# A change to a kernel

A Trainium2 kernel in raw Bass. Each change is traced through the code before it is run; then its result is given, and at the end why.

## The inputs

From the reference program:

~~~python
D_MODEL = 1024
BATCH = 1
SEQ = 1024
DEPTH = 2
GRID_W = 64
CTX_LEN = 256
N_EVEN = (DEPTH + 1) // 2
N_ODD = DEPTH // 2
D_FF = -(-(8 * D_MODEL) // (3 * 256)) * 256
NORM_EPS = 1e-6
D_HY = D_MODEL // 2
HY_ORDER = 2
HY_SHORT = 3
HY_EMB = 33
HY_BANDS = (HY_EMB - 1) // 2
HY_FILTER_ORDER = 64
HY_FAST_DECAY = 0.3
HY_SLOW_DECAY = 1.5
HY_TARGET = 1e-2
MLA_HEADS = 8
MLA_NOPE = 64
MLA_ROPE = 32
MLA_V = 64
MLA_Q_RANK = 384
MLA_KV_RANK = 256
MLA_SCALE = (MLA_NOPE + MLA_ROPE) ** -0.5
ROPE_AXIS = MLA_ROPE // 2
ROPE_BASE = 10000.0
Q_BLOCK = 128
EVEN_IN = (HY_ORDER + 1) * D_HY + MLA_Q_RANK + MLA_KV_RANK + MLA_ROPE
EVEN_MIX = D_HY + MLA_HEADS * MLA_V
D_RNN = 1280
RG_BLOCKS = 10
RG_BW = D_RNN // RG_BLOCKS
RG_CONV = 4
RG_C = 8.0
kernel_name = 'hybrid_hyena_mla_rglru_flow_block'
~~~

The reference program's inputs, by name, type and shape:

~~~text
x: float32 [1, 1024, 1024]
c: float32 [1, 1024]
ctx: float32 [1, 256, 1024]
c_ctx: float32 [1024]
ada_w: float32 [2, 1024, 6144]
ada_b: float32 [2, 6144]
norm1_g: float32 [2, 1024]
norm2_g: float32 [2, 1024]
ffn_w_in: float32 [2, 1024, 5632]
ffn_w_out: float32 [2, 2816, 1024]
ev_w_in: float32 [1, 1024, 2208]
hy_short_w: float32 [1, 3, 1536]
hy_short_b: float32 [1, 1536]
hy_w1: float32 [1, 33, 64]
hy_b1: float32 [1, 64]
hy_w2: float32 [1, 64, 64]
hy_b2: float32 [1, 64]
hy_w3: float32 [1, 64, 1024]
hy_freq: float32 [1, 64]
hy_bias: float32 [1, 2, 512]
mla_q_norm_g: float32 [1, 384]
mla_w_uq: float32 [1, 384, 768]
mla_kv_norm_g: float32 [1, 256]
mla_w_ukv: float32 [1, 256, 1024]
mla_qk_g_q: float32 [1, 96]
mla_qk_g_k: float32 [1, 96]
ev_w_out: float32 [1, 1024, 1024]
rg_w_in: float32 [1, 1024, 2560]
rg_conv_w: float32 [1, 4, 1280]
rg_conv_b: float32 [1, 1280]
rg_w_a: float32 [1, 2, 10, 128, 128]
rg_b_a: float32 [1, 2, 1280]
rg_w_x: float32 [1, 2, 10, 128, 128]
rg_b_x: float32 [1, 2, 1280]
rg_lambda: float32 [1, 2, 1280]
rg_w_out: float32 [1, 1280, 1024]
~~~

## The kernel

This version passes the check below. Parts that the changes do not touch are left out, as marked.

~~~python
import math
from contextlib import ExitStack, contextmanager
import numpy as np
import concourse.bass as bass
from concourse import mybir
F32 = mybir.dt.float32
F32R = mybir.dt.float32r
ACT = mybir.ActivationFunctionType
ALU = mybir.AluOpType
AX_X = mybir.AxisListType.X
P = 128
D = 1024
KT = D // P
LAT, CTX = 1024, 256
T = LAT + CTX
# ... lines 16 to 28 left out
D_RNN = 1280
RT = D_RNN // P
# ... lines 31 to 33 left out
BANK = 512
# ... lines 35 to 51 left out
SS0 = 2000
# ... lines 53 to 57 left out
R0 = H0 + 2 * KT * T
# ... lines 59 to 73 left out
        self.name, self.pairs, self.uses = name, pairs, uses
# ... lines 75 to 83 left out
    _p.w0, _p.a0, _p.last = _w, _a, _p is PHASES[-1]
# ... lines 85 to 100 left out
        before = self.n
# ... lines 102 to 114 left out
class Kernel:
    def __init__(self, nc, ctx, dram):
        self.nc, self.ctx, self.d, self.placed, self.past = nc, ctx, dram, {}, []
        self.bank = ctx.enter_context(nc.psum_tensor("bank", [P, 8, BANK], F32))
        self.acc = [self.bank[:, 3 * s:3 * s + 3, :].rearrange("p b n -> p (b n)") for s in range(2)]
        self.w = [self.at(f"w_raw{s}", W0 + s * WS, [P, WS]) for s in range(2)]
        self.w_hi = [self.at(f"w_hi{s}", S0 + 2 * s * WS, [P, WS], F32R) for s in range(2)]
        self.w_lo = [self.at(f"w_lo{s}", S0 + (2 * s + 1) * WS, [P, WS], F32R) for s in range(2)]
# ... lines 123 to 133 left out
        self.w_full = [self.sem(f"weights_landed{s}") for s in range(2)]
        self.split_hi = [self.sem(f"weights_hi{s}") for s in range(2)]
        self.split_lo = [self.sem(f"weights_lo{s}") for s in range(2)]
        self.half_done, self.hi_ready = self.sem("half_done"), self.sem("hi_ready")
        self.acc_full = [self.sem(f"sums_ready{s}") for s in range(2)]
        self.acc_free = [self.sem(f"sums_read{s}") for s in range(2)]
# ... lines 140 to 166 left out
        CH = D_HY // 2
# ... lines 168 to 178 left out
    def at(self, name, word, shape, dt=F32):
        key = (word, tuple(shape), str(dt))
        if key not in self.placed:
            self.placed[key] = self.nc.alloc_sbuf_tensor_at(name, shape, dt, offset=BASE + 4 * word)
        return self.placed[key]
# ... lines 184 to 196 left out
def load_pair(k, e, p):
    for s in range(2):
        e.dma_start(k.w[s][:, :], k.d["weights"][p, s]).then_inc(k.w_full[s], 16)
def load_next(k, e, p):
    for s in range(2):
        e.wait_ge(k.split_lo[s], p + 1)
        e.dma_start(k.w[s][:, :], k.d["weights"][p + 1, s]).then_inc(k.w_full[s], 16)
# ... lines 204 to 206 left out
def full(use):
    return use + 2
def split_hi(k, e, s, pair, sem, count):
    e.wait_ge(k.w_full[s], pair * 16 + 16)
    e.wait_ge(sem, count)
    e.activation(k.w_hi[s][:, :], k.w[s][:, :], ACT.Copy).then_inc(k.split_hi[s], 1)
def split_lo(k, e, s, pair):
    e.wait_ge(k.split_hi[s], pair + 1)
    e.tensor_tensor(k.w_lo[s][:, :], k.w[s][:, :], k.w_hi[s][:, :].bitcast(F32), ALU.subtract
                    ).then_inc(k.split_lo[s], 1)
def product(k, e, s, out, kt, rhs, tokens, at=0, stride=P, first=True, last=True, ready=None, base=0):
    for kk in range(kt):
        if ready:
            e.wait_ge(ready, base + kk + 1)
        hi, lo = rhs(kk)
        c1 = at + kk * stride
        passes = ((k.w_hi[s], hi), (k.w_hi[s], lo), (k.w_lo[s], hi))
        for n, (w, x) in enumerate(passes):
            for c, m in CHUNKS[tokens]:
                mm = e.matmul(out[:, c:c + m], w[:, c1:c1 + P], x[:, c:c + m],
                              start=(first and kk == 0 and n == 0), stop=(last and kk == kt - 1 and n == 2))
    return mm
FIRST_ORDER = [(kk, s) for kk in range(KT - 2) for s in range(2)] + [(kk, s) for s in range(2) for kk in (KT - 2, KT - 1)]
def first_pair(k, e, pair, use, rhs, tokens, base):
    for s in range(2):
        e.wait_ge(k.split_lo[s], pair + 1)
        e.wait_ge(k.acc_free[s], use + 1)
    for kk, s in FIRST_ORDER:
        if s == 0:
            e.wait_ge(k.hi_ready, base + kk + 1)
        hi, lo = rhs(kk)
        c1 = kk * P
        passes = ((k.w_hi[s], hi), (k.w_lo[s], hi), (k.w_hi[s], lo))
        for n, (w, x) in enumerate(passes):
            if s == 0 and n == 2:
                e.wait_ge(k.h_ready, base + kk + 1)
# ... lines 243 to 245 left out
        if kk == KT - 1:
            mm.then_inc(k.acc_full[s], 1)
def item(k, e, s, pair, use, rhs, tokens, ready=None, base=0):
    e.wait_ge(k.split_lo[s], pair + 1)
    e.wait_ge(k.acc_free[s], use + 1)
    product(k, e, s, k.acc[s], KT, rhs, tokens, ready=ready, base=base).then_inc(k.acc_full[s], 1)
NORM_TILES = [NT, NT, NT, LAT // P]
SPARE_FIRST, SPARE_AHEAD, SPARE_BEHIND = 36, 20, 10
def spare(k, e, count, bank=0):
    for _ in range(count):
        e.matmul(k.bank[:, bank, 0:P], k.ones[:, :], k.ident[:, :], start=True, stop=True)
def spare_ahead(k, e, ph):
    e.wait_ge(k.acc_free[0], ph.a0 + ph.uses + 1)
    spare(k, e, SPARE_AHEAD)
class Norm:
# ... lines 261 to 299 left out
    def apply(self, k, e):
        def low(kk):
            e.wait_ge(k.hi_ready, self.h_base + kk + 1)
            for who, a, b in self.people:
                ins = e.scalar_tensor_tensor(
                    out=k.h_lo[:, kk, a:b], in0=self.xr[:, kk % 2, a:b], scalar=k.coef_b(self.n, who, kk),
                    in1=k.h_hi[:, kk, a:b].bitcast(F32), op0=ALU.add, op1=ALU.subtract)
            ins.then_inc(k.h_ready, 1)
# ... lines 308 to 367 left out
        for half in range(2):
# ... lines 369 to 391 left out
        part = k.mods[:, :].rearrange("p (m w) -> p m w", w=2)[:, 0:ADA_FIRST, :]
# ... lines 393 to 407 left out
        for who, first, count in ((0, 0, LATE), (1, LATE, BOTH)):
# ... lines 409 to 411 left out
        for n, who, at in ((2, 0, 0), (2, 1, 0), (3, 0, 24)):
# ... lines 413 to 480 left out
def prologue(k):
# ... lines 482 to 507 left out
    with nc.Block() as block:
# ... lines 509 to 529 left out
        def _(e):
            for s in range(2):
                e.sem_inc(k.acc_free[s], 1)
                e.sem_inc(k.acc_full[s], 1)
# ... lines 534 to 631 left out
        def _(e):
# ... lines 633 to 638 left out
            e.sem_inc(k.sq_ready, KT)
            e.sem_inc(k.ss_done, KT)
    k.sqs += KT
FILTER_PASSES = [(order, half) for order in range(2) for half in range(2)]
# ... lines 643 to 653 left out
        at = [(b, kk) for kk in range(4, KT)] + [(b + 1, kk) for kk in (3, 4)]
        for m in range(tiles):
            events[at[m]].append(("tile", p, m))
        at = [(b + 2, kk) for kk in range(2, KT)] + [(b + 3, kk) for kk in (1, 2, 3)]
# ... lines 658 to 661 left out
def even_in(k):
# ... lines 663 to 667 left out
    CH = D_HY // 2
# ... lines 669 to 679 left out
    centre, done, steps_sem, stored = k.sem("tap1"), k.sem("conv3_done"), k.sem("conv3_steps"), k.sem("u_stored")
# ... lines 681 to 683 left out
    w0, a0 = ph.w0, ph.a0
# ... lines 685 to 688 left out
    TILES = [(t + c * NT // 2, min(2, NT // 2 - t)) for t in range(0, NT // 2, 2) for c in range(2)]
# ... lines 690 to 702 left out
    with nc.Block() as block:
# ... lines 704 to 717 left out
        def _(e):
            def filter_inputs(p):
                order, half = FILTER_PASSES[p]
                cols = slice(order * D_HY + half * CH, order * D_HY + (half + 1) * CH)
                e.dma_start(win[:, :, :], d["window"][:, :, half * CH:(half + 1) * CH]).then_inc(pass_landed, 16)
# ... lines 723 to 725 left out
            e.sem_inc(uc_free, 2)
# ... lines 727 to 729 left out
            for i in range(CONV):
                e.wait_ge(done, i + 1)
                e.dma_start(d["u"][i], uc[:, i % 2, :]).then_inc(stored, 16)
                e.wait_ge(stored, 16 * (i + 1))
                e.sem_inc(uc_free, 1)
# ... lines 735 to 740 left out
        def _(e):
            def tile(i):
                s, pair = i % 2, i // 2
                e.wait_ge(k.split_lo[s], w0 + pair + 1)
                e.wait_ge(k.acc_free[s], a0 + pair + 1)
                for kk in range(KT):
                    hi, lo = k.rhs_h(kk)
# ... lines 748 to 751 left out
                    if kk == KT - 1:
                        mm.then_inc(k.acc_full[s], 1)
# ... lines 754 to 764 left out
            def filter_tile(p, m):
                first, count = TILES[m]
# ... lines 767 to 793 left out
        def _(e):
            def copy_spectrum(p, g):
                order, half = FILTER_PASSES[p]
# ... lines 797 to 808 left out
            for i in range(ITEMS):
                s, pair = i % 2, i // 2
# ... lines 811 to 814 left out
                e.wait_ge(k.acc_full[s], full(a0 + pair))
# ... lines 816 to 819 left out
                elif i < CONV + LT:
# ... lines 821 to 825 left out
                    e.activation(lat[:, i - CONV, :], k.acc[s][:, 0:T], ACT.Copy).then_inc(k.acc_free[s], 1)
                else:
                    e.activation(rope[0:ROPE, :], k.acc[s][0:ROPE, 0:T], ACT.Copy).then_inc(k.acc_free[s], 1)
# ... lines 829 to 837 left out
        def _(e):
            steps = Steps(e, steps_sem)
            def weigh(p, m):
                first, count = TILES[m]
# ... lines 842 to 845 left out
            def butterflies(p):
# ... lines 847 to 855 left out
                e.sem_inc(xh_ready, 1)
                butterfly_lat(e, steps, hw[:, 0:M_LAT], xh, spec[:, 0:10])
                e.sem_inc(xh_ready, 1)
            def row_sums(n):
# ... lines 860 to 868 left out
                e.sem_inc(early_used, 1)
            norm.apply(k, e)
            for i in range(ITEMS):
                s, pair = i % 2, i // 2
                if pair + 1 < ph.pairs:
                    split_lo(k, e, s, w0 + pair + 1)
                if i < CONV:
                    e.wait_ge(centre, i + 1)
                    n = 0
                    for a, b in ((0, LAT), (LAT, T)):
                        for tap, lo, hi, sh in ((0, a + 1, b, -1), (2, a, b - 1, 1)):
# ... lines 880 to 885 left out
                            else:
                                ins.then_inc(k.acc_free[s], 1)
                    e.wait_ge(k.acc_free[s], a0 + pair + 2)
                    e.sem_inc(done, 1)
# ... lines 890 to 929 left out
def latents(k):
# ... lines 931 to 941 left out
    at = R0 + 8000
# ... lines 943 to 952 left out
    kr_full, kr_sq, kr_ms, kr_sd, kr_read, eps_set = (k.stage_sem("m_kr_" + n) for n in ("full", "sq", "ms", "sd", "read", "eps"))
# ... lines 954 to 974 left out
    with nc.Block() as block:
# ... lines 976 to 1036 left out
        def _(e):
# ... lines 1038 to 1047 left out
            def high(t):
                cols = slice(t * P, (t + 1) * P)
                e.activation(lat_hi[:, 0:LT, cols], lat[:, :, cols], ACT.Copy).then_inc(hi_done, 1)
# ... lines 1051 to 1085 left out
        def _(e):
            steps = Steps(e, steps_sem)
            def low(t):
                cols = slice(t * P, (t + 1) * P)
                e.wait_ge(hi_done, t + 1)
                e.tensor_tensor(lat_lo[:, 0:LT, cols], lat[:, :, cols], lat_hi[:, 0:LT, cols].bitcast(F32), ALU.subtract
                                ).then_inc(lo_done, 1)
# ... lines 1093 to 1108 left out
            e.sem_inc(kr_read, 1)
# ... lines 1110 to 1148 left out
def attention(k):
# ... lines 1150 to 1155 left out
    acc = k.at("a_psum", R0 + 5120, [P, 2, 2, BANK])
# ... lines 1157 to 1209 left out
    with nc.Block() as block:
# ... lines 1211 to 1220 left out
        def _(e):
            def high(h):
                if h >= 2:
                    e.wait_ge(slot_full, unit_slot[(h - 1) * UNITS - 1] + 1)
                e.tensor_copy(k_hi[h % 2][0:QD, :], kT[0:QD, h, :]).then_inc(hi_ready, 1)
                e.tensor_copy(q_hi[h % 2][0:QD, :], qT[0:QD, h, :]).then_inc(hi_ready, 1)
# ... lines 1227 to 1477 left out
def out_pass(k, e, s, kk, w, x, first=False, last=False, chunks=CHUNKS[T]):
    for c, m in chunks:
        mm = e.matmul(k.acc[s][:, c:c + m], w[s][:, kk * P:(kk + 1) * P], x[kk][:, c:c + m], start=first, stop=last)
    return mm
def out_ahead(k, e, yr_read, sums):
    ph = PH["ev_out"]
    for s in range(2):
        e.wait_ge(k.split_hi[s], ph.w0 + 1)
        e.wait_ge(k.acc_free[s], ph.a0 + 1)
# ... lines 1487 to 1490 left out
    for s in range(2):
        e.wait_ge(k.split_lo[s], ph.w0 + 1)
# ... lines 1493 to 1499 left out
def turn_pair(k, e, order, h, m, bank):
    CH = D_HY // 2
# ... lines 1502 to 1511 left out
def turn_early(k, e, n, maxima, count):
    if n < 3:
        e.wait_ge(k.hy_v_in, 16)
        e.wait_ge(maxima, count)
# ... lines 1516 to 1530 left out
def turn_sums(k, e, h, n, bank, minus):
    CH = D_HY // 2
# ... lines 1533 to 1570 left out
def first_butterfly(k, e, steps, h):
    e.wait_ge(k.zt_read, 4 * h + 4)
    butterfly_lat(e, steps, k.hy_zt[0][h], k.hy_xh[0][h], k.hy_bt[0][h])
    e.sem_inc(k.xh_ready, 1)
def hyena(k):
    nc, d = k.nc, k.d
    CH = D_HY // 2
# ... lines 1578 to 1600 left out
    minus, minus_ready = k.at("h_minus", SS0 + 4 * CH, [P, P]), k.stage_sem("y_minus")
# ... lines 1602 to 1617 left out
    with nc.Block() as block:
# ... lines 1619 to 1752 left out
        def _(e):
# ... lines 1754 to 1758 left out
            def product_terms(order, part, h, pos):
# ... lines 1760 to 1763 left out
                hr, hi = (table[:, 2 * pos + n, h * CH:(h + 1) * CH] for n in range(2))
# ... lines 1765 to 1773 left out
                e.tensor_tensor(t[:, 0, 1, :], z2[:, 0, :], hi, ALU.mult).then_inc(sp_read, 1)
# ... lines 1775 to 1827 left out
            def gated(order, part, h, src):
                t0, n = (0, LAT) if part == "lat" else (LAT, CTX)
                count = 4 * order + (h + 1 if part == "lat" else h + 3)
# ... lines 1831 to 1834 left out
                e.wait_ge(z_ready, count)
            def late_butterfly(h):
                e.wait_ge(zt_read, TURNS + SUM_PAIRS * (h + 1))
                butterfly_of_sums(e, steps, zt[1][h], xh[1][h], k.hy_bt[1][h])
                e.sem_inc(xh_ready, 1)
            for order in range(2):
# ... lines 1841 to 1846 left out
                for h in range(2):
                    e.wait_ge(zt_read, TURNS + LATE_TURNS + 1 + h if order else 9 + h)
                    butterfly_ctx(e, steps, zt_c[h], xh_c[h])
                    e.sem_inc(xh_ready, 1)
# ... lines 1851 to 1862 left out
                if order:
                    for s in range(2):
                        split_lo(k, e, s, PH["ev_out"].w0)
# ... lines 1866 to 1888 left out
def add_branch(k, e, s, m, gate, old, tokens):
    for n, (a, b) in enumerate(((0, LAT), (LAT, T))[:1 + (tokens > LAT)]):
        ins = e.scalar_tensor_tensor(out=k.x[:, m, a:b], in0=k.acc[s][:, a:b], scalar=gate(m, n),
                                     in1=old[:, m, a:b], op0=ALU.mult, op1=ALU.add)
    ins.then_inc(k.acc_free[s], 1)
def square_tile(k, e, s, m, use, base, sq, tokens):
    e.wait_ge(k.acc_free[s], use + 2)
    e.wait_ge(k.ss_done, base + m - 1)
    e.activation(sq[:, s, 0:tokens], k.x[:, m, 0:tokens], ACT.Square).then_inc(k.sq_ready, 1)
def sum_squares(k, e, cleared, base, sq, tokens):
    e.memset(k.ss[:, 0:tokens], 0.0).then_inc(cleared, 1)
    e.wait_ge(cleared, 1)
    for m in range(KT - 1):
        e.wait_ge(k.sq_ready, base + m + 1)
        e.tensor_tensor(k.ss[:, 0:tokens], k.ss[:, 0:tokens], sq[:, m % 2, 0:tokens], ALU.add).then_inc(k.ss_done, 1)
        e.wait_ge(k.ss_done, base + m + 1)
def last_square(k, e, base, sq, tokens):
    e.wait_ge(k.sq_ready, base + KT)
    e.wait_ge(k.ss_done, base + KT - 1)
    e.tensor_tensor(k.ss[:, 0:tokens], k.ss[:, 0:tokens], sq[:, (KT - 1) % 2, 0:tokens], ALU.add).then_inc(k.ss_done, 1)
def even_out(k):
    nc, d, ph = k.nc, k.d, PH["ev_out"]
    w0, a0 = ph.w0, ph.a0
    base = k.sqs
# ... lines 1913 to 1918 left out
    with nc.Block() as block:
        @block.sync
        def _(e):
            e.dma_start(k.x[:, 0:2, :], d["x"][:, 0:2, :]).then_inc(x_in, 16)
            load_next(k, e, w0)
# ... lines 1924 to 1926 left out
            with e.Fori(0, ph.pairs - 1) as i:
                load_next(k, e, i + (w0 + 1))
            e.wait_ge(x_in, 32)
        @block.tensor
        def _(e):
            def high(s, kk):
                e.wait_ge(k.ev_z_hi, EV_ORDER.index(kk) + 1)
                out_pass(k, e, s, kk, k.w_hi, k.ev_hi)
                out_pass(k, e, s, kk, k.w_lo, k.ev_hi)
            def low(s, kk):
                n = EV_ORDER.index(kk)
                e.wait_ge(k.ev_z_lo, n + 1)
                mm = out_pass(k, e, s, kk, k.w_hi, k.ev_lo, last=(n == KT - 1))
                if n == KT - 1:
                    mm.then_inc(k.acc_full[s], 1)
            low(0, 4)
            high(0, 2)
            low(0, 5)
            high(0, 3)
            low(0, 6)
            low(1, 4)
            low(0, 7)
            low(1, 5)
            low(0, 0)
            low(1, 6)
            low(0, 1)
            low(1, 7)
            low(0, 2)
            high(1, 2)
            low(0, 3)
            low(1, 0)
            low(1, 1)
            high(1, 3)
            low(1, 2)
            low(1, 3)
            with e.Fori(0, ph.pairs - 1) as i:
                for s in range(2):
                    item(k, e, s, i + (w0 + 1), i + (a0 + 1), lambda kk: (k.ev_hi[kk], k.ev_lo[kk]), T)
            spare_ahead(k, e, ph)
        @block.scalar
        def _(e):
            for kk in EV_ORDER[6:8]:
                e.activation(k.ev_hi[kk][:, :], source(kk), ACT.Copy).then_inc(k.ev_z_hi, 1)
            for i in range(ph.pairs):
                for s in range(2):
                    if i + s < ph.pairs:
                        split_hi(k, e, s, i + (w0 + 1), k.acc_full[s], full(i + a0))
                    square_tile(k, e, s, i * 2 + s, i + a0, base, sq, T)
                    e.dma_start(d["x_mid"][:, i * 2 + s, :], k.x[:, i * 2 + s, :]).then_inc(k.x_stored, 16)
        @block.vector
        def _(e):
# ... lines 1978 to 1981 left out
            for i in range(ph.pairs):
                for s in range(2):
                    if i + s < ph.pairs:
                        split_lo(k, e, s, i + (w0 + 1))
                    e.wait_ge(x_in, 32 if i else 16)
                    e.wait_ge(k.acc_full[s], full(i + a0))
                    add_branch(k, e, s, i * 2 + s, lambda m, n: rows[:, m, n:n + 1], k.x, T)
            last_square(k, e, base, sq, T)
        @block.gpsimd
        def _(e):
            sum_squares(k, e, cleared, base, sq, T)
# ... lines 1993 to 1999 left out
class Seven:
# ... lines 2001 to 2004 left out
    def __init__(self, k, layer):
        self.tokens = T if layer == 0 else LAT
        self.half = h = self.tokens // 2
# ... lines 2008 to 2020 left out
        at = R0 + room + 3 * WS
        self.s1 = k.at("s1_raw", at, [P, WS // 2])
        at += WS // 2
        part = lambda name, at: k.at(f"{name}{layer}", at, [P, self.banks, self.cols])
        self.u, self.c22, self.c21, self.sg = (part(name, at + n * h) for n, name in enumerate(("u", "c22", "c21", "sg")))
        whole = lambda name, at: k.at(f"{name}{layer}", at, [P, 2 * self.banks, self.cols])
        self.sg_whole, self.hid_whole = whole("sg_whole", at), whole("hid_whole", at + 2 * h)
# ... lines 2028 to 2044 left out
def ffn_by_seven(k, layer):
    nc, d, ph = k.nc, k.d, PH[f"ffn{layer}"]
    w0, a0, last = ph.w0, ph.a0, ph.last
    base = k.sqs
    f = Seven(k, layer)
    N, H, KH = f.tokens, f.half, f.kh
# ... lines 2051 to 2060 left out
    hid_hi, hid_lo = [pair[:, 0] for pair in tail_pair], [pair[:, 1] for pair in tail_pair]
# ... lines 2062 to 2067 left out
    s4 = [k.at(f"s4_{n}", at, [P, half_w]) for n, at in enumerate((SS0, SS0 + half_w, f.rr_at, f.rr_at + half_w))]
# ... lines 2069 to 2071 left out
    half = KT // 2
    sem = lambda name: (k.sem if last else k.stage_sem)(f"f{layer}_{name}")
# ... lines 2074 to 2086 left out
    ends = sem("stored" if last else "cleared")
# ... lines 2088 to 2125 left out
    if spread_rows:
        late = [k.at("ada_rows0", SS0, [P, D // 2]), k.c["rows"]]
        c_row = [k.at(f"c_row{n}", at, [P, D // 2]) for n, at in enumerate((SS0 + D // 2, f.rr_at))]
# ... lines 2129 to 2133 left out
    with nc.Block() as block:
        @block.sync
        def _(e):
            def load_a(s, n):
                if n:
                    e.wait_ge(s_lo_done, 7 * n + (0, -1)[s])
                else:
                    e.wait_ge(k.split_lo[s], s0)
                e.dma_start(k.w[s][:, :], d["weights"][s0 + n, s]).then_inc(k.w_full[s], 16)
# ... lines 2143 to 2174 left out
            def load_ahead(r, o, s):
# ... lines 2176 to 2178 left out
                e.dma_start(k.w[s][:, :], d["weights"][s0 + ahead_item(r, o), s]).then_inc(k.w_full[s], 16)
            def load_behind(r, o):
# ... lines 2181 to 2184 left out
                e.dma_start(k.w[s][:, :], d["weights"][s0 + behind_item(r, o), s]).then_inc(k.w_full[s], 16)
# ... lines 2186 to 2204 left out
            load_next(k, e, w0)
# ... lines 2206 to 2281 left out
            for i in range(KH):
                if i + 1 < KH or not last:
                    load_next(k, e, out_pair + i)
# ... lines 2285 to 2293 left out
        def _(e):
            def store_y(c, fresh, n, name, m, h, sem, count):
                src = {"sg": f.sg, "c21": f.c21, "c22": f.c22, "u": f.u}[name]
                place = d["y"][c, :, m, h * H:(h + 1) * H].rearrange("p (b n) -> p b n", b=f.banks)
                e.wait_ge(sem, count)
# ... lines 2299 to 2319 left out
            if not last:
                e.wait_ge(s_lo_done, behind(ROUNDS - 1, KH))
                sum_squares(k, e, ends, base, sq, N)
        @block.tensor
        def _(e):
            norm.tensor(k, e)
            def three(pieces, c1, s, hi, lo, r, ready=None):
                for n, (w, x) in enumerate(((k.w_hi[s], hi), (k.w_lo[s], hi), (k.w_hi[s], lo))):
                    if ready and n == 2:
                        e.wait_ge(*ready)
# ... lines 2330 to 2336 left out
            def plain_ahead():
                for s in range(2):
                    e.wait_ge(k.split_lo[s], w0 + 1)
                    e.wait_ge(k.acc_free[s], a0 + 1)
# ... lines 2341 to 2347 left out
            def plain_behind():
                for s, h, upper in ((0, 1, 0), (0, 1, 1), (1, 1, 0), (0, 0, 0), (0, 0, 1), (1, 1, 1), (1, 0, 0), (1, 0, 1)):
                    if (h, upper) == (1, 0):
                        e.wait_ge(k.split_lo[s], w0 + 2)
# ... lines 2352 to 2375 left out
            def pair(n, first=False):
# ... lines 2377 to 2437 left out
            pair(0, True)
            with e.Fori(0, LAST) as i:
                pair((i, 1))
# ... lines 2441 to 2446 left out
            for m in range(KT):
                s = m % 2
                e.wait_ge(k.split_lo[s], out_pair + m // 2 + 1)
                e.wait_ge(k.acc_free[s], a0 + m // 2 + 1)
                if m < 2:
                    e.wait_ge(gate, behind_gate(ROUNDS, 0) - 1 + m)
                product(k, e, s, k.acc[s], TAIL, rhs, N, ready=hid_lo_done if m == 0 else None).then_inc(k.acc_full[s], 1)
            if not last:
                spare_ahead(k, e, ph)
        @block.scalar
        def _(e):
# ... lines 2458 to 2483 left out
            def weights_hi(n, j, first=False):
# ... lines 2485 to 2488 left out
                if j in (0, 4, 5):
                    e.wait_ge(k.w_full[j == 5], of(n, 16, 16 * (s0 + 1)))
# ... lines 2491 to 2522 left out
            def slot_hi(r, o, j):
                e.wait_ge(p_done, slot_use(r, o, j))
                if j == 0:
                    e.wait_ge(k.w_full[0], 16 * (s0 + ahead_item(r, o) + 1))
                elif j in (4, 5):
                    e.wait_ge(k.w_full[o % 2], 16 * (s0 + behind_item(r, o) + 1))
# ... lines 2529 to 2544 left out
            split_hi(k, e, 1, w0, k.acc_full[1], a0 + 1)
# ... lines 2546 to 2553 left out
            split_hi(k, e, 0, w0 + 1, plain_full[0], 1)
            silu_plain(0)
            split_hi(k, e, 1, w0 + 1, plain_full[1], 1)
# ... lines 2557 to 2587 left out
            for r in range(ROUNDS):
# ... lines 2589 to 2598 left out
                for o in range(KH):
# ... lines 2600 to 2602 left out
                    if not fresh and o + 1 == KH:
                        for s in range(2):
                            e.wait_ge(s_hi_done, behind(r, KH))
                            e.sem_inc(k.split_hi[s], ALL)
                    for n in range(3):
# ... lines 2608 to 2613 left out
                        elif n == 0 and not fresh:
                            split_hi(k, e, 0, out_pair, p_done, behind(r, o) + 1)
# ... lines 2616 to 2620 left out
            split_hi(k, e, 1, out_pair, p_done, ahead(ROUNDS, 0))
            for m in range(KT):
                s, use = m % 2, a0 + m // 2
                if m + 2 < KT or (m == KT - 2 and not last):
                    split_hi(k, e, s, out_pair + m // 2 + 1, k.acc_full[s], full(use))
                if last:
                    e.wait_ge(k.acc_free[s], use + 2)
                    e.dma_start(d["out"][:, m, :], k.x[:, m, 0:LAT]).then_inc(ends, 16)
                else:
                    square_tile(k, e, s, m, use, base, sq, N)
            if last:
                e.wait_ge(ends, 16 * KT)
        @block.vector
        def _(e):
# ... lines 2635 to 2705 left out
            def outer_sums(n, first=False):
                for s in range(2):
                    e.wait_ge(k.w_full[s], of(n, 16, 16 * (s0 + 1)))
# ... lines 2709 to 2807 left out
            split_lo(k, e, 1, w0)
# ... lines 2809 to 2821 left out
            split_lo(k, e, 0, w0 + 1)
# ... lines 2823 to 2825 left out
            split_lo(k, e, 1, w0 + 1)
# ... lines 2827 to 2885 left out
            def first_sums(r, o):
                for s in range(2):
                    e.wait_ge(k.w_full[s], 16 * (s0 + ahead_item(r, o) + 1))
# ... lines 2889 to 2969 left out
            for s in range(2):
                e.wait_ge(s_lo_done, behind(ROUNDS - 1, KH))
                e.sem_inc(k.split_lo[s], ALL)
            split_lo(k, e, 0, out_pair)
            hidden_lo(2)
            split_lo(k, e, 1, out_pair)
            for m in range(KT):
                s, use = m % 2, a0 + m // 2
# ... lines 2978 to 2986 left out
                if m + 2 < KT or (m == KT - 2 and not last):
                    split_lo(k, e, s, out_pair + m // 2 + 1)
                e.wait_ge(y_added, 2 * m + 2)
                e.wait_ge(k.acc_full[s], full(use))
                add_branch(k, e, s, m, lambda m, n: rows[:, m, n:n + 1], k.x, N)
            if not last:
                last_square(k, e, base, sq, N)
    if not last:
        k.sqs += KT
def rg_lru(k):
    nc, d, ph = k.nc, k.d, PH["rg_in"]
    w0, a0 = ph.w0, ph.a0
    norm = Norm(k, 2)
    y = k.at("y", X0, [P, RT, LAT])
# ... lines 3001 to 3008 left out
    xc_hi, xc_lo = k.at("rg_xc_hi", R0 + 7 * T, [P, T], F32R), k.at("rg_xc_lo", SS0, [P, T], F32R)
    xc_hi_done, xc_lo_done, gw_hi_done, gw_lo_done = (k.sem("r_" + n) for n in ("xc_hi", "xc_lo", "gw_hi", "gw_lo"))
    centre, conv, gw_in, steps_sem = k.sem("r_centre"), k.sem("r_conv"), k.sem("r_gw"), k.sem("r_steps")
    decay, root, v_ready, y_done, gelu_done = (k.sem("r_" + n) for n in ("decay", "root", "v", "y", "gelu"))
# ... lines 3013 to 3015 left out
    third_full, third_free = k.sem("r_third_full"), k.sem("r_third_free")
# ... lines 3017 to 3022 left out
    exp_scale = k.rg_sp[:, 0:20].rearrange("p (n g) -> p n g", g=2)
    tanh_scale = k.rg_sp[:, 60:80].rearrange("p (n g) -> p n g", g=2)
    ph_out = PH["rg_out"]
    w1, a1, base, half = ph_out.w0, ph_out.a0, k.sqs, RT // 2
    x_in, cleared, y_hi_done, y_lo_done = k.sem("ro_x_in"), k.sem("ro_cleared"), k.sem("ro_y_hi"), k.sem("ro_y_ready")
    y_hi = k.at("y_hi", H0, [P, RT, LAT], F32R)
    y_lo = k.at("y_lo", H0 + RT * LAT, [P, RT, LAT], F32R)
# ... lines 3030 to 3040 stand in the diff
        def _(e):
            e.dma_start(d["x_kept"], k.x[:, :, 0:LAT]).then_inc(kept, 16)
            k.clear_past(e)
            e.dma_start(gw[:, :, :], d["rg_gw"][0]).then_inc(gw_in, 16)
            with e.Fori(0, RT - 1) as i:
                load_next(k, e, i + w0)
                e.wait_ge(gw_lo_done, i + 1)
# ... lines 3048 to 3056 stand in the diff
            e.dma_start(x_rest[:, 0:1, :], d["x_kept"][:, 1:2, :]).then_inc(x_in, 16)
            e.wait_ge(x_in, 32)
            e.dma_start(x_rest[:, 1:, :], d["x_kept"][:, 2:, :]).then_inc(x_in, 16)
            with e.Fori(0, ph_out.pairs - 2) as i:
                load_next(k, e, i + (w1 + 2))
# ... lines 3062 to 3081 stand in the diff
        def _(e):
            norm.tensor(k, e)
            def gate(i, g, out, chunks):
                for p, (w, x) in enumerate(((gw_hi, xc_hi), (gw_lo, xc_hi), (gw_hi, xc_lo))):
                    if p == 2 and g == 0:
                        e.wait_ge(xc_lo_done, i + 1)
                    for c, at, n in chunks:
                        mm = e.matmul(out[:, at:at + n], w[:, g, :], x[:, c:c + n], start=(p == 0), stop=(p == 2))
                return mm
            def gates_beside(i, s, g):
                e.wait_ge(k.acc_free[s], i * 2 + (a0 + 2))
                gate(i, g, k.acc[s], LATENT)
                gate(i, 2 * s, k.acc[s], context(2 * s))
                gate(i, 2 * s + 1, k.acc[s], context(2 * s + 1)).then_inc(k.acc_full[s], 1)
            def gate_products(i, first):
                e.wait_ge(gw_lo_done, i + 1)
                e.wait_ge(xc_hi_done, i + 1)
                if not first:
                    e.wait_ge(third_free, i * 2)
                gate(i, 0, third, LATENT).then_inc(third_full, 1)
                gates_beside(i, 0, 1)
                gates_beside(i, 1, 2)
                e.wait_ge(third_free, i * 2 + 1)
                gate(i, 3, third, LATENT).then_inc(third_full, 1)
            first_pair(k, e, w0, a0, k.rhs_h, (T, LAT), norm.h_base)
            gate_products(0, True)
            with e.Fori(0, RT - 1) as b:
# ... lines 3109 to 3144 stand in the diff
                        e.wait_ge(k.split_lo[h], i * 2 + (w1 + 2 + s + 1))
# ... lines 3146 to 3152 stand in the diff
        def _(e):
            split_hi(k, e, 1, w0, k.acc_full[1], a0 + 1)
            norm.scalar(k, e)
            e.wait_ge(kept, 16)
            e.sem_inc(y_done, 1)
            e.sem_inc(mixed, 1)
            def branches(i, first):
                e.wait_ge(k.acc_full[0], full(i * 2 + a0))
                e.activation(xc[:, :], k.acc[0][:, 0:T], ACT.Identity, scale=taps[:, i, 2:3],
                             bias=k.rg_b[:, bass.ds(i, 1)]).then_inc(centre, 1)
                split_hi(k, e, 0, i + (w0 + 1), k.acc_full[0], full(i * 2 + a0))
                e.wait_ge(gw_in, i * 16 + 16)
                if not first:
                    e.wait_ge(third_full, i * 2)
                e.activation(gw_hi[:, :, :], gw[:, :, :], ACT.Copy).then_inc(gw_hi_done, 1)
                e.wait_ge(conv, i + 1)
                e.activation(xc_hi[:, :], xc[:, :], ACT.Copy).then_inc(xc_hi_done, 1)
                e.activation(k.cc[:, 0:1], k.ones[:, 0:1], ACT.Gelu_apprx_tanh).then_inc(gelu_done, 1)
                e.wait_ge(k.acc_full[1], full(i * 2 + a0))
# ... lines 3172 to 3177 stand in the diff
                    return e.activation(rg[:, g, t0:t0 + n], src, ACT.Sigmoid, bias=bias_now[:, g:g + 1])
                def read_beside(s, g):
                    e.wait_ge(k.acc_full[s], full(i * 2 + (a0 + 1)))
                    read(g, k.acc[s][:, 0:LAT], 0, LAT).then_inc(part_read, 1)
                    read(2 * s, k.acc[s][:, LAT:LAT + CTX], LAT, CTX).then_inc(part_read, 1)
                    read(2 * s + 1, k.acc[s][:, LAT + CTX:LAT + 2 * CTX], LAT, CTX).then_inc(k.acc_free[s], 1)
                e.wait_ge(bias_ready, i + 1)
                e.wait_ge(third_full, i * 2 + 1)
                read(0, third, 0, LAT).then_inc(third_free, 1)
                read_beside(0, 1)
                read_beside(1, 2)
                e.wait_ge(third_full, i * 2 + 2)
                read(3, third, 0, LAT).then_inc(third_free, 1)
                for s in range(2):
                    e.wait_ge(k.acc_free[s], i * 2 + (a0 + 3))
                e.wait_ge(third_free, i * 2 + 2)
                e.wait_ge(part_read, i * 4 + 4)
# ... lines 3195 to 3200 stand in the diff
                    e.activation(th[:, dr, :], rg[:, 2 * dr, :], ACT.Tanh, scale=tanh_scale[:, i, dr:dr + 1]).then_inc(acts, 1)
                e.wait_ge(acts, i * 4 + 4)
                for dr in range(2):
                    e.activation(rg[:, 2 * dr, :], a[:, dr, :], ACT.Square).then_inc(decay, 1)
                for dr in range(2):
                    e.wait_ge(v_ready, i * 2 + (dr + 1))
                    e.activation(th[:, dr, :], th[:, dr, :], ACT.Sqrt).then_inc(root, 1)
                if more:
                    e.wait_ge(gated, i + 1)
                    branches(i + 1, False)
            branches(0, True)
# ... lines 3212 to 3222 stand in the diff
                    split_hi(k, e, 0, w1 + t + 1, k.half_done, t)
                    if t < KT - 1:
                        split_hi(k, e, 1, w1 + t + 1, k.acc_full[s], full(use))
                square_tile(k, e, s, t, use, base, sq, LAT)
                e.dma_start(d["x_mid"][:, t, 0:LAT], k.x[:, t, 0:LAT]).then_inc(k.x_stored, 16)
        @block.vector
        def _(e):
            steps = Steps(e, steps_sem)
            split_lo(k, e, 1, w0)
            norm.vector(k, e)
            def convolution(i):
                e.wait_ge(centre, i + 1)
                n = 0
                for tap, sh in ((0, -2), (1, -1), (3, 1)):
                    for lo0, hi0 in ((0, LAT), (LAT, T)):
                        lo, hi = lo0 + max(0, -sh), hi0 - max(0, sh)
                        ins = e.scalar_tensor_tensor(out=xc[:, lo:hi], in0=k.acc[0][:, lo + sh:hi + sh],
                                                     scalar=taps[:, i, tap:tap + 1], in1=xc[:, lo:hi],
# ... lines 3241 to 3244 left out
                        else:
                            ins.then_inc(k.acc_free[0], 1)
                steps.settle()
                e.wait_ge(k.acc_free[0], i * 2 + (a0 + 2))
                e.sem_inc(conv, 1)
            def low_half(b):
                e.wait_ge(y_hi_done, b + 1)
                e.tensor_tensor(y_lo[:, b, :], y[:, b, :], y_hi[:, b, :].bitcast(F32), ALU.subtract).then_inc(y_lo_done, 1)
            def block_of(i, more):
# ... lines 3254 to 3256 left out
                e.sem_inc(gated, 1)
                if more:
                    split_lo(k, e, 1, i + (w0 + 1))
                else:
                    for b in range(EARLY_LOW):
                        low_half(b)
# ... lines 3263 to 3269 left out
                e.sem_inc(mixed, 1)
                if more:
                    convolution(i + 1)
                    halves(i + 1)
                    split_lo(k, e, 0, i + (w0 + 2))
# ... lines 3275 to 3280 left out
                e.sem_inc(y_done, 1)
            def halves(i):
                e.wait_ge(gw_hi_done, i + 1)
                e.tensor_tensor(gw_lo[:, :, :], gw[:, :, :], gw_hi[:, :, :].bitcast(F32), ALU.subtract).then_inc(gw_lo_done, 1)
                e.wait_ge(xc_hi_done, i + 1)
                e.tensor_tensor(xc_lo[:, :], xc[:, :], xc_hi[:, :].bitcast(F32), ALU.subtract).then_inc(xc_lo_done, 1)
            convolution(0)
            halves(0)
            split_lo(k, e, 0, w0 + 1)
# ... lines 3290 to 3301 stand in the diff
                        split_lo(k, e, 1, w1 + t + 1)
                e.wait_ge(x_in, min(16 * (t + 1), 48))
                e.wait_ge(k.acc_full[s], full(use))
                e.scalar_tensor_tensor(out=k.x[:, t, 0:LAT], in0=k.acc[s][:, 0:LAT], scalar=rows[:, t, 0:1], in1=old(t),
                                       op0=ALU.mult, op1=ALU.add).then_inc(k.acc_free[s], 1)
            last_square(k, e, base, sq, LAT)
    k.release_past()
# ... lines 3309 to 3338 left out
def _filter_constants():
    zs, wins = [], []
    for length, n in ((LAT, N_LAT), (CTX, N_CTX)):
# ... lines 3342 to 3346 left out
        half = length // 2
        dist = np.abs(kk - half) / np.float32(max(half, 1))
# ... lines 3349 to 3365 left out
    kk, mm = w.shape
# ... lines 3367 to 3370 left out
    first = HT - 3 - ROUNDS * KT
# ... lines 3372 to 3382 left out
def layout(inp):
# ... lines 3384 to 3397 left out
    ri = a["rg_w_in"][0].reshape(KT, P, 2, RT, P)
    ri = ri[:, :, ::-1].transpose(3, 2, 1, 0, 4).reshape(RT, 2, P, WS)
    ro = a["rg_w_out"][0].reshape(2, RT // 2, P, KT, P)
    ro = ro.transpose(3, 0, 2, 1, 4).reshape(KT, 2, P, RT // 2 * P)
    ro = np.concatenate([ro, np.zeros((KT, 2, P, WS - RT // 2 * P), np.float32)], axis=-1)
    o["weights"] = np.ascontiguousarray(np.concatenate([
        _tiles(ev).reshape(9, 2, P, WS), _tiles(a["ev_w_out"][0]).reshape(4, 2, P, WS), _ffn(a, 0), ri, ro, _ffn(a, 1)]))
    assert len(o["weights"]) == ALL_PAIRS
# ... lines 3406 to 3417 left out
    o["rg_w"] = np.ascontiguousarray(a["rg_conv_w"][0].T.reshape(RT, P, 4).transpose(1, 0, 2).reshape(P, 40))
    o["rg_b"] = _columns(a["rg_conv_b"][0])
    gw = np.stack([a["rg_w_a"][0], a["rg_w_x"][0]], axis=1)
    o["rg_gw"] = np.ascontiguousarray(gw.transpose(2, 3, 0, 1, 4)).reshape(RT, P, 4, P)
    gb = np.stack([a["rg_b_a"][0], a["rg_b_x"][0]], axis=1).reshape(2, 2, RT, P)
    o["rg_ba"] = np.ascontiguousarray(gb.transpose(3, 2, 0, 1)).reshape(P, 40)
    o["rg_lam"] = np.ascontiguousarray(a["rg_lambda"][0].reshape(2, RT, P).transpose(2, 1, 0)).reshape(P, 20)
# ... lines 3425 to 3454 left out
~~~

## The check

Each version is built for the chip and then run in the instruction-level simulator with its race detector on. The run must end, and the outputs must be finite and agree with the reference within bounds. A version can fail by a data race, a semaphore race, a deadlock, NaN or inf, wrong values, a read of memory that it has not written, or a refusal by the build. The simulator fills memory that was never written with NaN and refuses most reads of bytes that still belong to an earlier tile. The race detector takes semaphore waits and drains, with what follows from them, as order. Queue order serves between TensorE's matmuls and transposes, except in the row-tile case below; on another engine it does not order a compute instruction's write after an earlier compute instruction's read, whatever the distance. It also counts as data races, when nothing orders them, two engines on one PSUM bank and 32-partition quadrant, reads included; two matmuls from different row tiles of one tiling mode into one bank and quadrant; and two Pool instructions in which different Q7 cores both read or both write the same 16 partitions, the cores being counted from each operand's start partition. A wait on an engine's compute instruction covers its earlier compute instructions. Most reads of SBUF or PSUM bytes last written under another tensor's name are refused, padding included.

## Change 1, to the kernel above

~~~diff
--- before.py
+++ after.py
@@ -3030,11 +3030,10 @@
     x_first = k.at("x_first", R0 + 8 * T, [P, 1, LAT])
     x_rest = k.at("x_rest", R0, [P, KT - 1, LAT])
     sq = k.at("sq_rg", R0 + KT * LAT, [P, 2, LAT])
-    wb_hi = k.at("wb_hi", SS0, [P, 2, half * P], F32R)
-    wb_lo = k.at("wb_lo", R0 + 9 * T, [P, 2, half * P], F32R)
+    wb = k.at("wb", SS0, [P, 2, half * P])
     assert 2 * half * P <= T and w1 == w0 + RT and a1 == a0 + 2 * RT
     rows = gate_rows(k, 1, 2)
-    EARLY_LOW = 2
+    EARLY_LOW, LOW_AHEAD = 2, 8
     old = lambda t: x_first[:, 0, :] if t == 0 else x_rest[:, t - 1, :]
     with nc.Block() as block:
         @block.sync
@@ -3048,9 +3047,14 @@
                 e.dma_start(gw[:, :, :], d["rg_gw"][i + 1]).then_inc(gw_in, 16)
             load_next(k, e, w0 + RT - 1)
             e.wait_ge(kept, 16)
-            load_next(k, e, w1)
+            e.wait_ge(third_full, 2 * RT)
+            for h in range(2):
+                e.wait_ge(k.w_full[h], w1 * 16 + 16)
+                e.dma_start(wb[:, h, :], d["weights"][w1 + 1, h][:, 0:half * P]).then_inc(k.w_full[h], 16)
             e.wait_ge(gated, RT)
             e.dma_start(x_first[:, :, :], d["x_kept"][:, 0:1, :]).then_inc(x_in, 16)
+            for h in range(2):
+                e.wait_ge(k.w_full[h], w1 * 16 + 32)
             load_next(k, e, w1 + 1)
             e.wait_ge(x_in, 16)
             e.wait_ge(y_done, RT + 1)
@@ -3062,20 +3066,10 @@
             e.wait_ge(x_in, 48)
         @block.gpsimd
         def _(e):
-            def halve(h, pair, hi, lo):
-                e.wait_ge(k.w_full[h], pair * 16 + 16)
-                e.tensor_copy(hi, k.w[h][:, 0:half * P]).then_inc(k.split_hi[h], 1)
-                e.wait_ge(k.split_hi[h], pair + 1)
-                e.tensor_tensor(lo, k.w[h][:, 0:half * P], hi.bitcast(F32), ALU.subtract).then_inc(k.split_lo[h], 1)
-            e.wait_ge(k.acc_full[1], full((RT - 1) * 2 + a0))
-            halve(1, w1, k.w_hi[1][:, 0:half * P], k.w_lo[1][:, 0:half * P])
-            for b in range(RT - 1):
-                e.wait_ge(y_done, b + 2)
-                e.tensor_copy(y_hi[:, b, :], y[:, b, :]).then_inc(y_hi_done, 1)
-            e.wait_ge(k.acc_free[1], a1 + 1)
-            e.wait_ge(third_free, 2 * RT)
-            for h in range(2):
-                halve(h, w1 + 1, wb_hi[:, h, :], wb_lo[:, h, :])
+            for h, done, count in ((0, k.half_done, 1), (1, k.acc_full[0], full(a1))):
+                e.wait_ge(done, count)
+                e.sem_inc(k.split_hi[h], 2)
+                e.sem_inc(k.split_lo[h], 2)
             e.wait_ge(k.acc_full[1], full(a1))
             sum_squares(k, e, cleared, base, sq, LAT)
         @block.tensor
@@ -3109,36 +3103,24 @@
                 item(k, e, 0, b + (w0 + 1), b * 2 + (a0 + 2), k.rhs_h, T)
                 item(k, e, 1, b + (w0 + 1), b * 2 + (a0 + 2), k.rhs_h, LAT)
                 gate_products(b + 1, False)
-            weights = (((k.w_hi[0], k.w_lo[0]), (k.w_hi[1], k.w_lo[1])),
-                       ((wb_hi[:, 0, :], wb_lo[:, 0, :]), (wb_hi[:, 1, :], wb_lo[:, 1, :])))
-            def one(t, b, part, x, first=False, last=False):
-                w, at = weights[t][b // half][part], b % half * P
+            def whole(t, b):
+                w = wb[:, b // half, :] if t else k.w[b // half]
                 for c, n in CHUNKS[LAT]:
-                    mm = e.matmul(k.acc[t][:, c:c + n], w[:, at:at + P], x[:, b, c:c + n], start=first, stop=last)
+                    mm = e.matmul(k.acc[t][:, c:c + n], w[:, b % half * P:(b % half + 1) * P], y[:, b, c:c + n],
+                                  start=(b == 0), stop=(b == RT - 1))
                 return mm
-            def high(t, b):
-                e.wait_ge(y_hi_done, b + 1)
-                one(t, b, 0, y_hi, first=(b == 0))
-                one(t, b, 1, y_hi)
-            def low(t, b):
-                e.wait_ge(y_lo_done, b + 1)
-                return one(t, b, 0, y_lo, last=(b == RT - 1))
             for t in range(2):
                 e.wait_ge(k.acc_free[t], a1 + 1)
                 for b in range(RT - 1):
                     if b % half == 0:
-                        e.wait_ge(k.split_lo[b // half], w1 + t + 1)
-                    high(t, b)
+                        e.wait_ge(k.w_full[b // half], (w1 + t) * 16 + 16)
+                    e.wait_ge(y_done, b + 2)
+                    mm = whole(t, b)
+                    if t == 0 and b == half - 1:
+                        mm.then_inc(k.half_done, 1)
             for t in range(2):
-                for b in range(half):
-                    mm = low(t, b)
-                if t == 0:
-                    mm.then_inc(k.half_done, 1)
-            for t in range(2):
-                for b in range(half, RT - 1):
-                    low(t, b)
-                high(t, RT - 1)
-                low(t, RT - 1).then_inc(k.acc_full[t], 1)
+                e.wait_ge(y_done, RT + 1)
+                whole(t, RT - 1).then_inc(k.acc_full[t], 1)
             with e.Fori(0, KT // 2 - 1) as i:
                 for s in range(2):
                     for h in range(2):
@@ -3146,7 +3128,7 @@
                         if h == 0:
                             e.wait_ge(k.acc_free[s], i + (a1 + 2))
                         rhs = lambda kk: (y_hi[:, h * half + kk, :], y_lo[:, h * half + kk, :])
-                        product(k, e, h, k.acc[s], half, rhs, LAT, first=(h == 0), last=(h == 1)
+                        product(k, e, h, k.acc[s], half, rhs, LAT, first=(h == 0), last=(h == 1), ready=y_lo_done, base=h * half
                                 ).then_inc(k.acc_full[s] if h else k.half_done, 1)
             spare_ahead(k, e, ph_out)
         @block.scalar
@@ -3172,6 +3154,9 @@
                 e.activation(y[:, i, :], k.acc[1][:, 0:LAT], ACT.Gelu_apprx_tanh).then_inc(k.acc_free[1], 1)
                 e.activation(bias_now, bias[:, i, :], ACT.Copy).then_inc(bias_ready, 1)
                 e.activation(k.cc[:, 1:2], k.ones[:, 0:1], ACT.Sigmoid).then_inc(sigmoid_ready, 1)
+            def cast(b):
+                e.wait_ge(y_done, b + 2)
+                e.activation(y_hi[:, b, :], y[:, b, :], ACT.Copy).then_inc(y_hi_done, 1)
             def gates(i, more):
                 e.wait_ge(mixed, i + 1)
                 def read(g, src, t0, n):
@@ -3195,6 +3180,9 @@
                 e.sem_inc(sig, 1)
                 if more:
                     split_hi(k, e, 1, i + (w0 + 1), k.acc_full[1], i * 2 + (a0 + 3))
+                else:
+                    for b in range(EARLY_LOW):
+                        cast(b)
                 e.wait_ge(y_done, i + 1)
                 for dr in range(2):
                     e.activation(a[:, dr, :], rg[:, 2 * dr, :], ACT.Exp, scale=exp_scale[:, i, dr:dr + 1]).then_inc(acts, 1)
@@ -3212,11 +3200,11 @@
             with e.Fori(0, RT - 1) as i:
                 gates(i, True)
             gates(RT - 1, False)
-            e.wait_ge(y_done, RT + 1)
-            e.wait_ge(y_hi_done, RT - 1)
-            e.activation(y_hi[:, RT - 1, :], y[:, RT - 1, :], ACT.Copy).then_inc(y_hi_done, 1)
-            split_hi(k, e, 0, w1 + 2, k.half_done, 1)
-            split_hi(k, e, 1, w1 + 2, k.acc_full[0], full(a1))
+            for b in range(EARLY_LOW, RT - 1):
+                cast(b)
+            split_hi(k, e, 0, w1 + 2, k.acc_full[0], full((RT - 1) * 2 + a0))
+            cast(RT - 1)
+            split_hi(k, e, 1, w1 + 2, k.acc_full[1], full((RT - 1) * 2 + a0))
             for t in range(KT):
                 s, use = t % 2, a1 + t // 2
                 if t >= 2:
@@ -3290,12 +3278,15 @@
             with steps.loop(RT - 1, 14) as i:
                 block_of(i, True)
             block_of(RT - 1, False)
-            for b in range(EARLY_LOW, RT):
+            split_lo(k, e, 0, w1 + 2)
+            for b in range(EARLY_LOW, LOW_AHEAD):
                 low_half(b)
-            split_lo(k, e, 0, w1 + 2)
-            split_lo(k, e, 1, w1 + 2)
             for t in range(KT):
                 s, use = t % 2, a1 + t // 2
+                if t == 1:
+                    for b in range(LOW_AHEAD, RT):
+                        low_half(b)
+                    split_lo(k, e, 1, w1 + 2)
                 if t >= 2:
                     split_lo(k, e, 0, w1 + t + 1)
                     if t < KT - 1:
~~~

### Trace

1. The hunks in order.
 - Constants: `wb_hi`/`wb_lo` (F32R) become one F32 `wb` at SS0, `[P, 2, 640]`. `LOW_AHEAD = 8` is new.
 - Sync: `load_next(k, e, w1)` is replaced by two DMAs into `wb` after `third_full >= 2*RT`. Two `w_full` waits are added before `load_next(k, e, w1 + 1)`.
 - Pool: the halving and the `y_hi` copies go. It now raises `split_hi[h]` and `split_lo[h]` by 2 after `half_done` or `acc_full[0]`.
 - TensorE: tiles 0 and 1 use raw `k.w`/`wb` times raw `y`. The later `product` gets `ready=y_lo_done`.
 - ScalarE: `cast(b)` writes `y_hi`, at three places. The two `split_hi` of pair w1+2 get new conditions.
 - VectorE: `low_half` runs 2..7 before the tile loop and 8, 9 at t=1. `split_lo(1, w1 + 2)` moves to t=1.

2. `wb` space and prior owner. It covers 2·640 = 1280 words from SS0, exactly T, the bytes of `xc_lo` (`[P, T]` at SS0). `xc_lo` is read by the third pass of each gate, and the last of these is `gate(i, 3, third, LATENT).then_inc(third_full, 1)` at i=9. That gives 20 = 2·RT, for which sync waits. The DMAs write each half under the name `wb` before any matmul reads it. The later `ss` memset on Pool keeps its wait `full(a1)` on `acc_full[1]`, raised by the last reader of `wb`, so it is ordered wherever `ss` lies.

3. `w_full` counts. Pair w1 brings 16·(w1+1). Sync waits for that, then the `wb` DMA brings 16·(w1+2), and sync waits again before loading pair w1+2 into `k.w`, which brings 16·(w1+3). Two DMAs in flight on one semaphore are what the Trainium skill's DMA page warns against. Here each is waited to its full count before the next, and TensorE waits `(w1 + t) * 16 + 16`, matching.

4. `split_hi`/`split_lo` counts. After pair w1-1 both stand at w1. Pool adds 2, giving w1+2, and sync's `load_next(w1 + 1)` waits for w1+2. Could Pool's +2 overlap an earlier increment? TensorE raised `half_done` only after the last `item` had waited `split_lo[0] >= w1`, so no. The scalar's next increment needs `w_full` at 16·(w1+3), hence sync, hence Pool. These counts have one path each.

5. Reuse of raw weights. `k.w[0]` is read by tile 0 for b=0..4; b=4 raises `half_done`. `k.w[1]` is read for b=5..9; b=9 raises `acc_full[0]` to `full(a1)`. Pool waits for exactly these, so the reload follows both.

6. Operand legality. Both matmul operands are F32 in SBUF and the output is a PSUM accumulator of two 512-column banks. Each group uses `start=(b == 0)` and `stop=(b == RT - 1)`, with acc[0] and acc[1] in different banks. Interleaving the two open groups therefore clears nothing of the other's.

7. Deadlock question. Scalar's `split_hi(0, w1 + 2)` blocks `cast(9)`. Its load needs `half_done`, which needs `y_done >= 6`, raw weights and `acc_free[0] >= a1+1`, none of which follows that split. `cast(0)`, `cast(1)` in `gates(9)` need `y_done` 2 and 3, already there, so the vector's early `low_half(0)`, `low_half(1)` proceed. Vector's `split_lo(0, w1+2)` needs only scalar. At t=1, `low_half(9)` needs `cast(9)`, which needs `y_done >= 11` from the end of the last block, already past. No cycle is visible.

8. `y_hi` over the old H0 contents. Scalar casts after `read_beside` has waited for `acc_full` past the last `item`, so TensorE's reads of the former operand are complete. The `w_hi` overwrites wait for `full((RT-1)*2+a0)`, the last `item`. These hold.

9. `y` and `k.x`. `y` is `k.at("y", X0, [P, RT, LAT])`: 10·1024 = 10240 words. `k.x` is sliced `[:, m, a:b]` with b up to T: 8·1280 = 10240 words. The declaration of `k.x` is left out, but the kernel saves `k.x` to `x_kept`, and scalar raises `y_done` the first time only after `kept`. `old` then comes from reloaded copies. That is the pattern of `y` lying over `k.x`. So tile t's output, words 1280t to 1280t+1023, overwrites `y`.

10. TensorE's reads of `y` against those writes. Vector t=0 waits for `whole(0, 9)`, issued after all `whole(1, b<9)`. Only `whole(1, 9)` remains, reading words 9216..10239, while t=0 writes 0..1023. The t=1 write waits for `acc_full[1]`, which covers `whole(1, 9)`. This side is closed.

11. Scalar's reads of `y`. Vector's `low_half(7)` waits `y_hi_done >= 8`, and `low_half(9)` waits 10 before the t=1 write. Casts are covered.

12. Vector's own reads of `y`. `low_half(b)` reads `y[:, b, :]`. The t=0 write hits y[0], read by the early `low_half(0)`. Whether a settle in the last block covers that is in lines left out. The t=1 write covers words 1280..2303, which are y[1] from column 256 and y[2] columns 0..255 (2048..2303). `low_half(2)` now runs after the last block, following `split_lo(0, w1 + 2)`.

13. What orders `low_half(2)`'s read before the t=1 write? The vector's waits between them, in turn:
 - `y_hi_done`, from scalar casts that depend on `y_done`, raised before `low_half(2)`;
 - `x_in >= 16` and 32, whose DMAs hang on `gated`, `y_done` and `kept`;
 - `acc_full[0] >= full(a1)`, from raw-`y` matmuls;
 - `split_hi[1] >= w1+3`, from scalar after `w_full[1]`, sync, Pool and `acc_full[0]`;
 - `acc_full[1] >= full(a1)`, again raw `y`.
 None follows `y_lo_done >= 3`.

14. In the old code every `low(t, b)` waited `y_lo_done >= b + 1` before `acc_full[t]`, so the vector's wait on `acc_full` came back round to its own reads. The new `whole` never waits on `y_lo_done`; the first such waits stand in the later `product`, whose `acc_full[0]` value is waited for only at t=2. Queue order on VectorE does not order a write after an earlier read under this check. The Trainium skill's VectorE page says a next op that is not held may start before the earlier one has finished. No drain is printed on this path.

15. Tile 2 and later: `acc_full[0] >= full(a1 + 1)` follows `product` with `y_lo_done` up to 10, so those writes are ordered. Only the first tiles are open.

16. Weighing: weights, counts, banks and progress close. The open place is the t=1 write of `k.x[:, 1, 0:LAT]` over `y[:, 2, 0:256]`, still read by `low_half(2)` with nothing ordering the two. It rests on `k.x` lying at X0, which the saving and restoring strongly imply. A data race is forecast, on every schedule, since no wait connects the two.

Verdict before the run: it fails with a data race (chance of passing: 11 in 100).

### Result

The version failed with a data race.

~~~text
RaceCondition: Single-core race (core 0)
READ(w_raw0_49) without proper synchronization with prior op WRITE(w_raw0_49) that updates weights_landed0 to 1024, but this READ only waited on weights_landed0 >= 992. The prior op is SDMA packets on HWDGE queue of SP (qSPDynamicHW) engines 0,1,2,3,4,5,6,7,8,9,10,11,12,13,14,15 (#485 on engine 0).
Prior Instruction I-16935 :  SP DMACopy wait:S[weights_lo0]>=63 out=[dt.float32@w_raw0_49_set:[[1024, 128], [1, 1024]]] in=[dt.float32@in_weights_set+16515072:[[1024, 128], [1, 1024]]] queue=qSPDynamicHW mode=Copy oob_is_err=True cce_op=AluOpType.bypass single_packet=False ant_dge_precooked=True  update:S[weights_landed0]+=16
Current Instruction I-18200 : DVE TensorTensor wait:S[weights_hi0]>=64 out=[dt.float32r@w_lo0_53_set:[[1024, 128], [1, 1024]]] in=[dt.float32@w_raw0_49_set:[[1024, 128], [1, 1024]], dt.float32@w_hi0_51_set:[[1024, 128], [1, 1024]]] op=AluOpType.subtract  update:S[weights_lo0]++1
~~~

## Trying a fix

The DVE read is `split_lo(k, e, 0, w1 + 2)`: it waits for `weights_hi0` at 64, yet only 992 of `weights_landed0` is ordered before it. The DMA of pair 63 brings 1024, so w1 is 61. Step 4 starts slot 0 at the wrong count. `branches(9)` runs `split_hi(k, e, 0, i + (w0 + 1), ...)` for pair w1, and block 8 runs `split_lo` for it, so slot 0 already stands at 62; slot 1 stands at 61. Pool's `e.sem_inc(k.split_hi[h], 2)` then makes 64 before pair 63 lands. Pool must add 1 for slot 0 and 2 for slot 1, on both semaphores. The race of steps 13 and 14 has its own cause; a VectorE wait for `y_lo_done` at 8 closes it before the first output write.

~~~diff
--- before.py
+++ after.py
@@ -3069,6 +3069,6 @@
             for h, done, count in ((0, k.half_done, 1), (1, k.acc_full[0], full(a1))):
                 e.wait_ge(done, count)
-                e.sem_inc(k.split_hi[h], 2)
-                e.sem_inc(k.split_lo[h], 2)
+                e.sem_inc(k.split_hi[h], h + 1)
+                e.sem_inc(k.split_lo[h], h + 1)
             e.wait_ge(k.acc_full[1], full(a1))
             sum_squares(k, e, cleared, base, sq, LAT)
@@ -3282,4 +3282,5 @@
             for b in range(EARLY_LOW, LOW_AHEAD):
                 low_half(b)
+            e.wait_ge(y_lo_done, LOW_AHEAD)
             for t in range(KT):
                 s, use = t % 2, a1 + t // 2
~~~

Both slots now reach 63 through Pool, and 64 needs ScalarE's split of the landed pair. Sync's wait for `split_lo[0]` at 63 also counts VectorE's read of pair w1 before the reload. The added wait covers the reads of `y[0]` to `y[7]`; its eight increments come from `low_half` calls that stand before it on VectorE, and nothing that those need waits for it, so no cycle arises. Left-out uses of the SS0 bytes or another hidden race remain the risk, a moderate one. Chance of passing: 80 in 100.

The patched version passed the check.

The run confirms that the two hunks together pass; the patched version was not run on a chip. The patch cures the reported fault and keeps the raw-weight tiles. No run tested the wait on `y_lo_done` alone, and its need rests on where `k.x` lies, a left-out line. A wait for 3 just before the t=1 write would also order the read of `low_half(2)` before that write; the order of `low_half(0)` before the t=0 write would then still rest on left-out lines.

## Why change 1 failed

The rule comes from the code: the count that a split pair's reader awaits on `split_hi[h]` stands for that pair landed and split only while the increments before it come to one for each earlier pair of that slot. Before the change Pool's `halve` kept to this. It raised each count by 1 per pair, after `e.wait_ge(k.w_full[h], pair * 16 + 16)`, and it took pair w1 for slot 1 alone.

A chip can be harmed, depending on timing: the Trainium skill's DMA page says that data has landed only at the full count, and here VectorE can subtract with stale raw and high weights.

The trace in hindsight. The verdict was right, but it named another cause than the one reported. Step 4's "both stand at w1" is false for slot 0, and its "These counts have one path each" fails too, since Pool alone can supply the count that belongs to ScalarE's split. Its "so no" on overlap is not shown for slot 0 either: a wait for `split_lo[0] >= w1` does not cover VectorE's increment to w1+1. Step 7's "needs only scalar" is false for the same reason. Step 16's "weights, counts, banks and progress close" is false for the counts and, through them, for the weights.

Steps 12 to 14 named another race, `low_half(2)` against the t=1 write. The message does not report it, and no run isolated it. The patched version orders those reads before any output write.

To carry over. When a bulk semaphore increment replaces per-slot work, recount each slot's starting value from the last loop trip, since a prefetch may have put one slot a step ahead; an overshoot lets a consumer pass without its producer.
